# Hybrid block: Fourier mixing, Hyena long convolution, output projection, squared-ReLU MLP

A Trainium2 kernel in Tile, and a series of changes to it. Each change is traced through the code, then its result is given.

The kernel normalises and projects the input, mixes it by a Fourier path and by a Hyena path of FFT long convolutions, projects the result out, and applies a two-layer MLP whose products are arranged as `m1` to `m7`. In `hyena`, eight `Block` objects (two orders times four channel tiles) go through a software pipeline: `first` fills `self.G`, `second` multiplies by the filter spectrum, `inverse` fills `self.V`, `turn` fills `self.W`, and `gate` writes back into `zz`. While block `i` runs `second`, block `i + 1` runs `first`, and the two blocks before it finish their inverse stages and gates. TensorE writes PSUM tiles that all come from `pa`, one tag with `bufs=8`, and ScalarE and VectorE evacuate them. Tile derives the semaphores and slot waits from the tiles each instruction reads and writes.

## The inputs

The reference program's inputs, by name, type and shape:

~~~text
x: float32 [1, 2048, 1024]
g_mix: float32 [1, 1024]
w_in: float32 [1, 1024, 2048]
conv_w: float32 [1, 3, 1536]
conv_b: float32 [1, 1536]
filt_w0: float32 [1, 33, 64]
filt_b0: float32 [1, 64]
filt_w_inner: float32 [1, 2, 64, 64]
filt_b_inner: float32 [1, 2, 64]
filt_freq: float32 [1, 64]
filt_w_out: float32 [1, 64, 2048]
long_d: float32 [1, 2, 512]
g_fourier: float32 [1, 512]
g_hyena: float32 [1, 512]
w_out: float32 [1, 1024, 1024]
g_mlp: float32 [1, 1024]
w_fc1: float32 [1, 1024, 4096]
w_fc2: float32 [1, 4096, 1024]
g_final: float32 [1024]
~~~

## The kernel

This version passes the check below. Parts that the changes do not touch are left out, as marked.

~~~python
import math
from contextlib import ExitStack
import numpy as np
import concourse.bass as bass
import concourse.tile as tile
from concourse import mybir
from concourse._compat import with_exitstack
F32 = mybir.dt.float32
FR = mybir.dt.float32r
BF16 = mybir.dt.bfloat16
AF = mybir.ActivationFunctionType
ALU = mybir.AluOpType
EPS = 1e-5
MAX_DECAY = math.log(1e-2) / 0.3
MIN_DECAY = math.log(1e-2) / 1.5
TAU = 2.0 * math.pi
MAGIC = 1.5 * 2.0**23
TAU_PARTS = (6.28125, 0.0019350051879882812, 3.019916e-07)
PI_IN = 3.1415925
def _tables():
    f32, f64 = np.float32, np.float64
    tau = 2.0 * np.pi
    T = {}
# ... lines 24 to 85 left out
    FF = np.zeros((64, 2, 17, 2, 2, 64), f64)
# ... lines 87 to 91 left out
    R = np.zeros((2, 64, 128), f64)
# ... lines 93 to 102 left out
def _fourier_order():
    order = []
    for b in range(2):
        gs = range(4 * b, 4 * b + 4)
        order += [64 * g + k for g in gs for k in range(1, 32)]
        order += [64 * g + k for c in (gs[:2], gs[2:]) for k in (0, 32) for g in c]
        order += [64 * g + 64 - k for g in gs for k in range(1, 32)]
    return order
P = 128
NT = 16
ORDER = ("m1", "m2", "m6", "m5", "m7", "m3", "m4")
@with_exitstack
def hybrid_block(ctx: ExitStack, tc: tile.TileContext, A, out):
    nc = tc.nc
    DRAM, PSUM = bass.MemoryType.DRAM, bass.MemoryType.PSUM
    dram = ctx.enter_context(tc.tile_pool(name="dram", bufs=1, space=DRAM))
    def scratch(name, shape):
        return dram.tile(shape, F32, tag=name, name=name)
# ... lines 121 to 131 left out
    cpool = ctx.enter_context(tc.tile_pool(name="cpool", bufs=1))
    ps = ctx.enter_context(tc.tile_pool(name="ps", bufs=2, space=PSUM))
    small = ctx.enter_context(tc.tile_pool(name="small", bufs=8))
    def pool(name, side="left"):
        return tc.tile_pool(name=name, bufs=1, side=side, reuse_waits="tile")
    def pa(nm):
        return ps.tile([P, 512], F32, tag="a", name=nm, bufs=8)
    def load(pl, tag, shape, src, bufs=1):
        t = pl.tile(shape, F32, tag=tag, name=tag, bufs=bufs)
        nc.sync.dma_start(t, src)
        return t
    ident = load(cpool, "ident", [P, P], A["ident"])
    gmix = load(cpool, "gmix", [P, 8], A["g_mix"])
    ones = cpool.tile([P, P], F32, tag="ones", name="ones")
    nc.vector.memset(ones, 1.0)
    def split(hi, lo, src, scale=None, eng=None):
        if scale is None:
            nc.scalar.copy(hi, src)
            (eng or nc.vector).tensor_sub(lo, src, hi)
        else:
            nc.scalar.mul(hi, src, scale)
            nc.vector.scalar_tensor_tensor(out=lo, in0=src, scalar=scale, in1=hi, op0=ALU.mult, op1=ALU.subtract)
    def mm3(o, lh, ll, rh, rl, start, stop, more=False):
        nc.tensor.matmul(o, lhsT=lh, rhs=rh, start=start, stop=False, skip_group_check=more)
        nc.tensor.matmul(o, lhsT=lh, rhs=rl, start=False, stop=False, skip_group_check=more)
        nc.tensor.matmul(o, lhsT=ll, rhs=rh, start=False, stop=stop, skip_group_check=more)
    def rsqrt(v, pl, nm, keep=None):
        s, r = (pl.tile(list(v.shape), F32, tag=f"{a}_{nm}", name=f"{a}_{nm}") for a in ("sq", "rc"))
        q = pl.tile(list(v.shape), F32, tag=f"nw_{nm}{keep or ''}", name=f"nw_{nm}", bufs=keep)
# ... lines 161 to 172 left out
    def rms(src, width, junk, nm, keep=None):
        ssq = small.tile([P, 1], F32, tag="ssq", name=f"ssq_{nm}")
        nc.scalar.activation(junk, src, AF.Square, accum_out=ssq)
        v = small.tile([P, 1], F32, tag="var", name=f"v_{nm}")
        nc.vector.tensor_scalar(out=v, in0=ssq, scalar1=1.0 / width, scalar2=EPS, op0=ALU.mult, op1=ALU.add)
        return rsqrt(v, small, "s", keep)
    def transposed(src, nm):
        for b in (0, 4):
            pt = pa(f"pt_{nm}")
            for k in range(4):
                nc.tensor.transpose(pt[:, 128 * k : 128 * k + 128], src[:, 128 * (b + k) : 128 * (b + k) + 128], ident)
            yield b, pt.rearrange("p (k t) -> p k t", k=4)
    x_t = A["x"].rearrange("(p t) d -> p t d", t=NT)
    def fourier_weights(wp):
# ... lines 187 to 189 left out
        for k in range(9):
            if k < 8:
# ... lines 192 to 195 left out
                wt[k] = wp.tile([P, 4, 128], F32, tag="wt", name="wt", bufs=2)
                nc.scalar.copy(wt[k], p.rearrange("p (c d) -> p c d", c=4))
            if k:
# ... lines 199 to 201 left out
                wr = wp.tile([P, 512], F32, tag="wr", name="wr", bufs=2)
# ... lines 203 to 205 left out
    def filter_hidden(fh):
# ... lines 207 to 210 left out
        for half in range(2):
            cur = {}
            for layer in range(3):
                for q in (2 * half, 2 * half + 1):
# ... lines 215 to 218 left out
                    a = fh.tile([P, 512], F32, tag="arg", name="arg", bufs=2)
                    nc.vector.tensor_scalar(out=a, in0=p, scalar1=fb[:, layer : layer + 1], scalar2=fb[:, 3:4], op0=ALU.add, op1=ALU.mult)
                    n = fh.tile([P, 512], F32, tag="turn", name="turn")
# ... lines 222 to 226 left out
                    if layer < 2:
                        cur[q] = fh.tile([P, 512], F32, tag="hid", name="hid", bufs=2)
# ... lines 229 to 231 left out
                    emb = fh.tile([P, 8, P], F32, tag="emb", name="emb", bufs=2)
# ... lines 233 to 239 left out
    def weights_in(wp, sets, stage):
        w = {}
        for h, s in enumerate(sets):
            src = wfd if s < 0 else A["w_in"][:, (1536, 512, 1024)[s] : (1536, 512, 1024)[s] + 512]
            for k in range(8):
                hi, lo = (wp.tile([P, 512], FR, tag=f"{n}{h}{k}", name=f"{n}{h}{k}") for n in ("wh", "wl"))
                pl, tag, bufs = stage[(8 * h + k) % len(stage)]
                if tag != "xt":
                    t = pl.tile([P, 512], F32, tag=tag, name="st", bufs=bufs)
                    nc.sync.dma_start(t, src[128 * k : 128 * k + 128, :])
                elif k % 2 == 0:
                    two = pl.tile([P, 2, 512], F32, tag=tag, name="st2", bufs=bufs)
# ... lines 252 to 261 left out
    def project(ip, fx, cps, sets, uf):
# ... lines 263 to 265 left out
        def fetch(i):
            if uf is None and i < NT:
                t = order[i]
                xts[t] = fx.tile([P, 1024], F32, tag="xt", name="xt", bufs=2)
                for c in (slice(0, 512), slice(512, 1024)) if i == 0 else (slice(0, 1024),):
                    nc.sync.dma_start(xts[t][:, c], x_t[:, t, c])
        def norm(t, xt):
            junk = xt if t == 15 else ip.tile([P, 1024], BF16, tag="junk", name="junk")
            rx[t] = rms(xt, 1024, junk, "x", NT)
        def front(t):
            xh = ip.tile([P, 8, P], FR, tag="xh", name="xh", bufs=2)
            xl = ip.tile([P, 8, P], FR, tag="xl", name="xl", bufs=2)
            xc = ip.tile([P, 8, P], F32, tag="xc", name="xc", bufs=2)
# ... lines 279 to 290 left out
        def convolve(t, h, s, p, r):
            cp, cw = cps[h], cws[s]
            def term(j, tag, bufs):
                m = cp.tile([P, 512], F32, tag=f"{tag}_{h}", name=tag, bufs=bufs)
                nc.vector.scalar_tensor_tensor(out=m, in0=p, scalar=r, in1=cw[:, j, :], op0=ALU.mult, op1=ALU.mult)
                return m
            def neighbour(j, d):
                full = cp.tile([P, 512], F32, tag=f"m2_{h}", name="full")
                nc.scalar.mul(full, p, r)
                m = cp.tile([P, 512], F32, tag=f"nb{j}_{h}", name="nb")
# ... lines 301 to 309 left out
            def finish(acc, m, tt):
                nc.vector.tensor_add(acc, acc, m)
                nc.sync.dma_start(gd[s][:, tt, :], acc)
# ... lines 313 to 338 left out
        for at, (i, h) in enumerate(parts):
# ... lines 340 to 366 left out
            if at % 2:
                yield
    def turned(dst, c, src):
        nc.vector.transpose(dst.rearrange("p c f e -> p c e f")[:, 8 * c : 8 * c + 8], src)
    def fourier(fp, uf, e1f, ffs):
        groups = [(0,)] + [(f, f + 1) for f in range(1, 17, 2)]
        G = fp.tile([P, 128, 32, 2], F32, tag="Gf", name="Gf")
# ... lines 374 to 379 left out
        def rows(i):
            n, p = len(groups[i]), pa("pf2")
            neg = fp.tile([P, 2, P], F32, tag="neg", name="neg", bufs=2)[:, 0:n]
# ... lines 383 to 398 left out
            sb = fp.tile([P, 2, 2, 62], F32, tag="sb", name="sb", bufs=2)[:, 0:n]
            nc.scalar.copy(sb, v[:, :, 132:256].rearrange("p s (c j) -> p s c j", c=2))
            row = fp.tile([P, 2, 388], F32, tag="row", name="row", bufs=2)[:, 0:n]
            def part(c, w):
                return row[:, :, c : c + 2 * w].rearrange("p s (c j) -> p s c j", c=2)
# ... lines 404 to 412 left out
    def filters(ctx, tp, fx, fp, gp, zp, zzs, norms, emb, wo, e1k, f2, dk8, tabs):
        e1h, e1l = (fp.tile([P, P], FR, tag=n, name=n) for n in ("e1h", "e1l"))
        split(e1h, e1l, e1k)
        longd = fp.tile([P, 8], F32, tag="longd", name="longd")
# ... lines 417 to 419 left out
        class Unit:
            def __init__(self, ct, n):
                self.ct, self.n = ct, n
            def generate(self, q):
                if q == 0:
                    i = units.index(self)
                    if i in (1, 4):
                        k = zp.tile([P, 2, 8, 32, 16], FR, tag="zz", name="k")
                        self.k = [k[:, j] for j in range(2)]
                    else:
                        self.k = [(sp if i in (2, 5, 7) else fp).tile([P, 8, 32, 16], FR, tag=n, name=n) for n in ("kh", "kl")]
                    self.acc = fp.tile([P, 4, 128], F32, tag="acc", name="acc", bufs=2)
# ... lines 432 to 442 left out
                k4 = fp.tile([P, 4, 128], F32, tag="kt", name="kt", bufs=2)
                nc.vector.tensor_mul(k4, p.rearrange("p (l c) -> p l c", l=4), dec)
                if q == 0:
                    self.k0 = fp.tile([1, 128], F32, tag="k0", name="k0", bufs=2)
# ... lines 447 to 451 left out
                else:
                    sq = fp.tile([P, 4, 128], F32, tag="sqr", name="sqr", bufs=2)
# ... lines 454 to 458 left out
            def normalise(self):
# ... lines 460 to 462 left out
                v = fp.tile([P, 1], F32, tag="vk", name="vk", bufs=2)
                nc.vector.tensor_scalar(out=v, in0=p[:, 0:1], scalar1=EPS, scalar2=None, op0=ALU.add)
                self.sc = rsqrt(v, fp, "k", 8)
                self.dk = fp.tile([P, 1], F32, tag="dk", name="dk", bufs=2)
                nc.vector.tensor_scalar(out=self.dk, in0=v, scalar1=self.sc, scalar2=longd[:, i : i + 1], op0=ALU.mult, op1=ALU.mult)
                if self.n:
                    both = fp.tile([P, 1], F32, tag="both", name="both", bufs=2)
                    nc.vector.tensor_scalar(out=both, in0=self.sc, scalar1=units[i - 4].sc, scalar2=None, op0=ALU.mult)
                    self.diag = fp.tile([P, 128], F32, tag="diag", name="diag")
                    nc.scalar.mul(self.diag, ident, both)
            def skip(self):
                p = pa("pdk")[0:1, 0:128]
                nc.tensor.matmul(p, lhsT=self.dk, rhs=ident, start=True, stop=False)
                nc.tensor.matmul(p, lhsT=ones[0:1, 0:1], rhs=self.k0, start=False, stop=True)
                hi, lo = (t[0:1, :, 0, :] for t in self.k)
                k0 = p.rearrange("p (c j) -> p c j", c=8)
                nc.scalar.copy(hi, k0)
                nc.vector.tensor_sub(lo, k0, hi)
                if self.n:
                    p = pa("pdiag")
                    nc.tensor.matmul(p[:, 0:128], lhsT=ones, rhs=self.diag, start=True, stop=True)
                    nc.scalar.copy(norms[:, self.ct], p[:, 0:128])
            def scale(self, q, eng):
                z = zzs[0][:, 4 * q : 4 * q + 4, 128 * self.ct : 128 * self.ct + 128]
                eng.tensor_mul(z, z, norms[:, self.ct : self.ct + 1, :].broadcast_to([P, 4, 128]))
            def stage1(self, c):
                if c == 0 and self is units[7]:
                    self.G = fp.tile([P, 64, 32, 2], F32, tag="kh", name="Gk")
                elif c == 0:
                    self.G = gp.tile([P, 64, 32, 2], F32, tag="Gk", name="Gk")
                p = pa("pk1")
                mm3(p, e1h, e1l, self.k[0][:, c], self.k[1][:, c], True, True)
                turned(self.G, c, p.rearrange("p (l c e) -> p c e l", c=8, e=2))
            def stage2(self, q):
                p = pa("pk2")
                for j in range(4):
                    nc.tensor.matmul(p[:, 128 * j : 128 * j + 128], lhsT=f2[:, 4 * q + j, :], rhs=self.G[:, :, 4 * q + j], start=True, stop=True)
                if q % 2 == 0:
                    self.ks = sp.tile([P, 8, 128], F32, tag="ks", name="ks", bufs=3)
                nc.scalar.copy(self.ks[:, 4 * (q % 2) : 4 * (q % 2) + 4, :], p.rearrange("p (f c) -> p f c", f=4))
                if q % 2:
                    dst = kd[self.ct][self.n].rearrange("h p s x -> (p s) h x")[:, :, 512 * q - 512 : 512 * q + 512]
                    nc.sync.dma_start(dst, self.ks.rearrange("p (h f) c -> p h (f c)", h=1).broadcast_to([P, 2, 1024]))
        units = [Unit(ct, n) for n in range(2) for ct in range(4)]
        decs = {}
        def decay(k):
            if k < 32:
                u, q = units[k // 4], 8 * (k % 4)
                pl, tag = (fx, "xt") if k >= 8 and k % 2 else (fp, "dec")
                decs[k] = pl.tile([P, 8, 128], F32, tag=tag, name="dec", bufs=2)
                nc.sync.dma_start(decs[k], A["decay"][u.ct][:, q : q + 8, :])
        for u in units[:2]:
            for q in range(8):
                u.generate(q)
                if u is units[1] and q == 3:
                    units[0].normalise()
                if u is units[1] and q == 7:
                    units[0].skip()
                yield
        sp = ctx.enter_context(pool("spectra", "right"))
        GENERATE = [(3, 5, 7, 7, 9, 11, 13, 15)] * 5 + [(7, 8, 9, 10, 11, 12, 13, 15)]
        LOAD = {(5, 0): 0, (5, 8): 1, (6, 0): 2, (6, 8): 3}
        SCALE = {(6, 5): 0, (6, 6): 1, (6, 8): 2, (6, 9): 3, (6, 10): 4, (6, 11): 5, (7, 10): 6, (7, 12): 7}
        LAST = ((), (), (), (), (), (0, 1, 2), (3, 4, 5), (6, 7))
        for i, u in enumerate(units):
            new = units[i + 1] if i < 7 else None
            def others(step):
                for j in (i, i - 1):
# ... lines 531 to 533 left out
                if (i, step) == (6, 5):
                    tabs.append(tp.tile([P, 32, P], F32, tag="emb", name="f2h"))
                    for f in range(0, 32, 8):
                        nc.sync.dma_start(tabs[0][:, f : f + 8], A["f2"][:, f : f + 8])
                if (i, step) in LOAD:
                    cs = slice(128 * LOAD[i, step], 128 * LOAD[i, step] + 128)
                    if not zzs:
                        zzs.append(zp.tile([P, NT, 512], F32, tag="zz", name="zz"))
                    nc.sync.dma_start(zzs[0][:, :, cs], gd[0][:, :, cs])
                if (i, step) in SCALE:
                    j = SCALE[i, step]
                    units[j // 2].scale(2 * (j % 2), nc.gpsimd)
                    units[j // 2].scale(2 * (j % 2) + 1, nc.vector)
            for c in range(8 if new else 0):
                u.stage1(c)
                if i == 0 and c == 6:
                    new.normalise()
                others(c)
            for q in range(8):
                u.stage2(q)
                if new and q == (2, 5, 5, 5, 5, 5, 4)[i]:
                    new.skip()
                if i == 6:
                    for c in LAST[q]:
                        new.stage1(c)
                if i and new and q == 1:
                    new.normalise()
                others(8 + q)
    def hyena(hp, wp, rp, zz, e1, b1, f2, a2, work):
        def big(nm):
            return (rp if nm == "W" else wp).tile([P, 64, 32, 2], F32, tag=nm, name=nm, bufs=1 if nm == "W" else 2)
        class Block:
            def __init__(self, n, ct):
                self.n, self.ct = n, ct
                self.cs = slice(128 * ct, 128 * ct + 128)
                self.y, self.ahead = {}, {}
            def load(self):
                self.xg = hp.tile([P, NT, 128], F32, tag="xg", name="xg", bufs=2)
                nc.sync.dma_start(self.xg, gd[1 + self.n][:, :, self.cs])
            def spectrum(self, q):
                if self is blocks[7] and q > 3:
                    if q == 4:
                        self.room = rp.tile([P, 4, 2, 4, 128], F32, tag="W", name="ks4")
                    ks = self.room[:, q - 4]
                else:
                    ks = hp.tile([P, 2, 4, 128], F32, tag="ks", name="ks", bufs=4)
                src = kd[self.ct][self.n].rearrange("h p s x -> (h p) s x")[:, :, 512 * q : 512 * q + 512]
                nc.sync.dma_start(ks.rearrange("p s f c -> p s (f c)"), src)
                if q == 0:
                    nc.scalar.copy(ks[64:65, 0, 0, :], ks[64:65, 1, 0, :])
                    for h in (0, 64):
                        nc.gpsimd.memset(ks[h : h + 1, 1, 0, :], 0.0)
                return ks
            def first(self, s):
                if s == 0:
                    self.G, self.z1 = big("G"), {}
                for sp, c in ((0, s), (1, s - 1)):
                    if not 0 <= c < 8:
                        continue
                    p = pa("pz1") if sp == 0 else self.z1[c]
                    h, lo = slice(64 * sp, 64 * sp + 64), 128 * self.ct + 16 * c
                    nc.tensor.matmul(p[:, 256 * sp : 256 * sp + 256], lhsT=e1[h, sp, :], rhs=zz[h, :, lo : lo + 16], start=True, stop=True)
                    if sp == 0:
                        self.z1[c] = p
                        nc.scalar.copy(small.tile([P, 1], F32, tag="ssq", name="z1"), p[:, 0:1])
                if s:
                    turned(self.G, s - 1, self.z1.pop(s - 1).rearrange("p (l c e) -> p c e l", c=8, e=2))
            def second(self, q):
                ks = self.ahead.pop(q) if q in self.ahead else self.spectrum(q)
                p = pa("pz2")
                for j in range(4):
                    nc.tensor.matmul(p[:, 128 * j : 128 * j + 128], lhsT=f2[:, 4 * q + j, :], rhs=self.G[:, :, 4 * q + j], start=True, stop=True)
                p3 = p.rearrange("p (f c) -> p f c", f=4)
                zs = hp.tile([P, 4, 128], F32, tag="zs", name="zs", bufs=4)
                nc.scalar.mul(zs[0:64], p3[64:128], -1.0)
                nc.scalar.copy(zs[64:128], p3[0:64])
                y = hp.tile([P, 4, 128], F32, tag="y", name="y", bufs=5)
                nc.vector.tensor_mul(y, p3, ks[:, 0])
                nc.gpsimd.tensor_mul(zs, zs, ks[:, 1])
                (nc.gpsimd if q in ((0, 1) if self is blocks[7] else (0, 1, 2, 3)) else nc.vector).tensor_add(y, y, zs)
                self.y[q] = y
            def inverse(self, q):
                if q == 0:
                    self.V = big("V")
                p = pa("pv")
                for j in range(4):
                    nc.tensor.matmul(p[:, 128 * j : 128 * j + 128], lhsT=a2[:, 4 * q + j, :], rhs=self.y[q][:, j, :], start=True, stop=True)
                nc.scalar.copy(self.V[:, :, 4 * q : 4 * q + 4].rearrange("p c f e -> p f c e"), p.rearrange("p (f c e) -> p f c e", f=4, e=2))
            def turn(self, c):
                if c == 0:
                    self.W = big("G" if self is blocks[6] else "W")
                turned(self.W, c, self.V.rearrange("p c f e -> p c e f")[:, 8 * c : 8 * c + 8])
            def gate(self, q):
                p = pa("pb")
                for sp in range(2):
                    h = slice(64 * sp, 64 * sp + 64)
                    rows = self.W[:, :, 16 * sp + 4 * q : 16 * sp + 4 * q + 4].rearrange("p c l e -> p l c e")
                    nc.tensor.matmul(p[h], lhsT=b1[:, h], rhs=rows, start=True, stop=True)
                nc.vector.tensor_mul(
                    zz[:, 4 * q : 4 * q + 4, self.cs], p.rearrange("p (t c) -> p t c", t=4), self.xg[:, 4 * q : 4 * q + 4, :]
                )
        LAG = 3
        TURNS = ((0,), (1,), (2, 3), (4, 5), (6, 7))
        LAST = ((0,), (1, 2), (3, 4), (5, 6), (7,))
        FIRSTS = ((0, 1), (2, 3), (4,), (5,), (6,), (7,), (8,), ())
        blocks = [Block(n, ct) for n in range(2) for ct in range(4)]
        for k in range(4):
            blocks[0].ahead[k] = blocks[0].spectrum(k)
            nc.sync.dma_start(a2[:, 8 * k : 8 * k + 8], A["a2"][:, 8 * k : 8 * k + 8])
        for s in range(9):
            blocks[0].first(s)
        for i in range(8):
            cur, old, older, new = (blocks[j] if 0 <= j < 8 else None for j in (i, i - 1, i - 2, i + 1))
            for q in range(8):
                if new and q == 7:
                    new.ahead[0] = new.spectrum(0)
                cur.second(q)
                if older and q == 1:
                    for k in range(4):
                        older.gate(k)
                if old:
                    if q < LAG:
                        old.inverse(8 - LAG + q)
                    else:
                        for c in (TURNS if new else LAST)[q - LAG]:
                            old.turn(c)
                if q >= LAG:
                    cur.inverse(q - LAG)
                if old and q == 3:
                    old.load()
                if i == 7:
# ... lines 665 to 673 left out
                    elif q == 6:
                        cur.load()
                if new:
                    for c in FIRSTS[q]:
                        new.first(c)
        old, older = blocks[7], blocks[6]
        for q in range(8 - LAG, 8):
            old.inverse(q)
# ... lines 682 to 698 left out
    class Out:
        def __init__(self, wp, zp, zz, gy):
            self.wp, self.zp, self.zz, self.gy, self.w, self.begun = wp, zp, zz, gy, [], {}
            self.raw, self.r = {}, {}
        def load(self, hp, k):
            self.raw[k] = hp.tile([P, 2, 4, 128], F32, tag="ks", name="ost", bufs=4).rearrange("p s f c -> p (s f c)")
            nc.sync.dma_start(self.raw[k], A["w_out"][128 * k : 128 * k + 128, :])
        def weights(self, hp, k):
            if k not in self.raw:
                self.load(hp, k)
            if k % 2 == 0:
                n = "GVGV"[k // 2]
                self.pair = self.wp.tile([P, 32, 128], F32, tag=n, name=n, bufs=2).bitcast(FR).rearrange("p (n f) c -> p n (f c)", n=4)
            hi, lo = (self.pair[:, 2 * (k % 2) + j, :] for j in range(2))
            split(hi, lo, self.raw[k], self.gy[:, k : k + 1])
            self.w.append((hi, lo))
        def fourier_rows(self, t, pl, tag, bufs, late=None):
            yf = pl.tile([P, 4, P], F32, tag=tag, name="yf", bufs=bufs)
            if late is not None:
                nc.scalar.copy(yf[:, 0, 0:1], late)
            src = yfd.rearrange("(b q) f c -> q f b c", b=2)
            dst = yf.rearrange("p (b n) c -> p b (n c)", b=2)
            nc.sync.dma_start(dst[0:64], src[:, t, :, 0:256])
            nc.sync.dma_start(dst[64:128], src[:, 16 - t, :, 132:388] if t else src[:, 16, :, 0:256])
            return yf.rearrange("p n c -> p (n c)")
        def parts(self, yn, yh, yl, t=0):
            pt = pa("pt_y")
            for k in range(4):
                nc.tensor.transpose(pt[:, 128 * k : 128 * k + 128], yn[:, 128 * k : 128 * k + 128], turn if t else ident)
            split(yh, yl, pt.rearrange("p (k t) -> p k t", k=4))
            return yh, yl
        def norms(self, hp):
            for t in tokens[0:2]:
                junk = hp.tile([P, 512], BF16, tag="yjunk", name="yjunk")
                self.r[t] = rms(self.zz[:, t, :], 512, junk, "h")
        def multiply(self, p, parts, g, h):
            cols = slice(512 * h, 512 * h + 512)
            for k in range(4):
                w = self.w[4 * g + k]
                mm3(p, parts[0][:, k, :], parts[1][:, k, :], w[0][:, cols], w[1][:, cols], g == 0 and k == 0, g == 1 and k == 3)
        def ahead(self, hp, late):
# ... lines 740 to 743 left out
            for y in rows:
                junk = hp.tile([P, 512], BF16, tag="yjunk", name="yjunk")
                nc.scalar.mul(y, y, rms(y, 512, junk, "f"))
            yield
            for t, yn in zip(tokens, rows):
                fronts.append(self.parts(yn, *(hp.tile([P, 4, P], F32, tag="y", name=n, bufs=5).bitcast(FR) for n in ("yh", "yl")), t))
# ... lines 750 to 756 left out
    def project_out(op, work, rp, b):
# ... lines 758 to 773 left out
        ):
            op.tile(shape, dt, tag=tag, name=tag, bufs=bufs)
        def front(t):
            r = []
            for g in range(2):
                if g == 0 and t in work.begun:
                    r.append(None)
                    continue
                y = work.zz[:, t, :] if g else work.fourier_rows(t, op, "oyf", 2)
                yn = op.tile([P, 512], F32, tag="oyn", name="oyn", bufs=2)
                yh, yl = (op.tile([P, 4, P], FR, tag=n, name=n, bufs=4) for n in ("oyh", "oyl"))
                nc.scalar.mul(yn, y, work.r[t] if g and t in work.r else rms(y, 512, yn, "fh"[g]))
                r.append(work.parts(yn, yh, yl, 0 if g else t))
            return r
        def back(t, f, z):
            xt = op.tile([P, 1024], F32, tag="oxt", name="oxt", bufs=2)
            nc.sync.dma_start(xt, x_t[:, t, :])
            x2 = op.tile([P, 1024], F32, tag="ox2", name="ox2", bufs=2)
# ... lines 792 to 802 left out
        def rows_up(x2, wait=()):
            hm = op.tile([P, 1024], F32, tag="hm", name="hm")
            r = rms(x2, 1024, hm, "m")
            nc.vector.scalar_tensor_tensor(out=hm, in0=x2, scalar=r, in1=gml, op0=ALU.mult, op1=ALU.mult)
            for t in wait:
                nc.scalar.copy(t[:, 0:4:2, 0:1], hm[:, 0:2].rearrange("p (k f) -> p k f", k=2))
            dst = op.tile([P, 8, P], F32, tag="raw", name="raw", bufs=3)
            for b, pt in transposed(hm, "m"):
                nc.scalar.copy(dst[:, b : b + 4], pt)
            return dst
        def combine(blk, j, left, right):
            b11, b21, b12, b22 = left[:, 0:4], left[:, 4:8], right[:, 0:4], right[:, 4:8]
            t1, t2, t3, t4 = (op.tile([P, 4, P], F32, tag="tb", name=n, bufs=4) for n in ("t1", "t2", "t3", "t4"))
            eng = nc.vector if 4 * blk + j == 7 else nc.gpsimd
            eng.tensor_sub(t1, b12, b11)
            eng.tensor_sub(t2, b22, t1)
            eng.tensor_sub(t3, b22, b12)
            eng.tensor_sub(t4, b21, t2)
            for n, src in {"m1": b11, "m2": b21, "m3": b22, "m4": t4, "m5": t1, "m6": t2, "m7": t3}.items():
                nc.sync.dma_start(bd[blk][n][:, :, 128 * j : 128 * j + 128], src)
        fronts, old, left = [front(t) for t in tokens[0:3]], None, None
        early = {}
        for i in range(NT + 1):
            if i == 11:
                wa, wb = fc1_weights(rp, 0, 0, old[:, 0:1])
                a11, a12 = wa[:, 0:4], wa[:, 4:8]
                sums = [op.tile([P, 4, P], F32, tag=f"es{j}", name=f"es{j}") for j in range(2)] + [a11, a12]
                for n, src in (("m1", a11), ("m2", a12), ("m5", sums[0]), ("m6", sums[1])):
                    if n == "m5":
                        fc1_sums(nc.gpsimd, wa, wb, sums)
                    early[n] = [op.tile([P, 4, P], FR, tag=f"ea{h}{n}", name=f"ea{h}{n}") for h in "hl"]
                    split(*early[n], src, None, nc.gpsimd)
            if i == 15:
                zf = work.zp.tile([P, NT, 512], FR, tag="zz", name="zf")
# ... lines 837 to 841 left out
            else:
# ... lines 843 to 847 left out
                for n, tag, src in (("m1", "oyn", following[0][:, 0:4]), ("m2", "oyf", following[0][:, 4:8])):
                    ahead[n] = [op.tile([P, 4, P], FR, tag=tag, name=f"eb{h}{n}", bufs=2) for h in "hl"]
                    split(*ahead[n], src)
                for n, tag in (("m5", "G"), ("m6", "V"), ("m3", "G"), ("m7", "V")):
                    t = work.wp.tile([P, 32, 128], F32, tag=tag, name=f"b{n}", bufs=2).bitcast(FR).rearrange("p (n f) c -> p n (f c)", n=8)
# ... lines 853 to 880 left out
    def fc1_weights(rp, f, pair, late=None):
        r = []
        for j, i in enumerate((f, f + 16)):
            t = rp[:, 2 * pair + j, :].rearrange("p (k f) -> p k f", k=8)
            if late is not None:
                nc.scalar.copy(t[:, 0, 0:1], late)
            nc.sync.dma_start(t, w1v[:, :, 128 * i : 128 * i + 128])
            r.append(t)
        return r
    def fc1_load(b, blk, n):
        nc.sync.dma_start(b[n][1].bitcast(F32), bd[blk][n])
    def fc1_split(b, n, eng=None):
        hi, lo = b[n]
        for k in (slice(0, 2), slice(2, 4)):
            split(hi[:, k], lo[:, k], lo[:, k].bitcast(F32), None, eng)
    def fc1_tokens(b, blk, n):
        fc1_load(b, blk, n)
        fc1_split(b, n)
    def fc1_product(p, a, b, start):
        for k in range(4):
            mm3(p, a[0][:, k, :], a[1][:, k, :], b[0][:, k, :], b[1][:, k, :], start and k == 0, k == 3, not start)
    def fc1_sums(eng, wa, wb, s):
        a11, a12, a21, a22 = wa[:, 0:4], wa[:, 4:8], wb[:, 0:4], wb[:, 4:8]
        eng.tensor_add(s[0], a21, a22)
        eng.tensor_sub(s[1], s[0], a11)
        eng.tensor_sub(s[2], a11, a21)
        eng.tensor_sub(s[3], a12, s[1])
    def fc1_activate(c, p, other, queue, f, n):
# ... lines 909 to 912 left out
        if f < 31:
            if other is not None:
                nc.scalar.activation(c, c, AF.Relu)
            nc.scalar.square(c, c)
# ... lines 917 to 920 left out
    def fc1_store(c, queue, f, n):
        blk, f = divmod(f, 16)
        queue.dma_start(ad[blk][n][f], c)
    w2v = A["w_fc2"].rearrange("(f p) d -> p f d", p=P)
    left, right = slice(0, 512), slice(512, 1024)
    def fc2_rows(blk, n, g):
        f, f2 = slice(2 * g, 2 * g + 2), slice(2 * g + 16, 2 * g + 18)
        b = {
            "m1": w2v[:, f, left],
            "m2": w2v[:, f2, left],
            "m3": w2v[:, f2, right],
            "m4": td[:, f, 2],
            "m5": td[:, f, 0],
            "m6": td[:, f, 3],
            "m7": td[:, f, 1],
        }
        return ad[blk][n][f].rearrange("f p t -> p f t"), b[n]
    def fc2_product(p, j, a, b, start):
        tk = slice(128 * j, 128 * j + 128)
        for g in range(2):
            mm3(p, a[0][:, g, tk], a[1][:, g, tk], b[0][:, g, :], b[1][:, g, :], start and g == 0, g == 1, not start)
    def fc1(mp, rp, zp, b, first, following, begun):
        def weights(wa, wb, step):
            a = {}
            a11, a12, a22 = wa[:, 0:4], wa[:, 4:8], wb[:, 4:8]
            def put(n, src, eng=None):
                a[n] = [mp.tile([P, 4, P], FR, tag=f"a{h}", name=f"a{h}{n}", bufs=9) for h in "hl"]
                split(*a[n], src, None, eng)
            if step == 0:
                s = None, None, a11, a12
            else:
                if step > 1:
                    put("m1", a11)
                    put("m2", a12, nc.gpsimd)
                s = [mp.tile([P, 4, P], F32, tag="sa", name=f"s{j}", bufs=4) for j in range(4)]
# ... lines 956 to 962 left out
        def keep(p, nm, i):
            t = mp.tile([P, 512], F32, tag="keep", name=nm, bufs=4)
            with tc.high_priority(offset=400 if i in (0, 15, 16, 17) else 0):
                nc.scalar.copy(t, p)
            return t
        def activate(f, half, h, p, other):
            c = mp.tile([P, 512], F32, tag="c", name="c", bufs=11)
            n = {(0, 0): "m1", (1, 0): "m2", (1, 1): "m4"}.get((half, h))
            fc1_activate(c, p, other, nc.sync if f < 30 else nc.scalar, f, n)
            acts[f, half, h] = c
        def sums(f):
            a11, a12, a21, a22 = (acts.pop((f, *k)) for k in ((0, 0), (1, 0), (0, 1), (1, 1)))
            s1, s2, s4 = (mp.tile([P, 512], F32, tag="c", name=n, bufs=11) for n in ("s1", "s2", "s4"))
            nc.vector.tensor_add(s1, a21, a22)
            nc.vector.tensor_sub(s2, s1, a11)
            nc.vector.tensor_sub(a21, a11, a21)
            nc.vector.tensor_sub(s4, a12, s2)
            for n, t in (("m6", s2), ("m5", s1), ("m3", s4), ("m7", a21)):
                fc1_store(t, nc.sync if f < 30 else nc.scalar, f, n)
        acts = {}
        mp.tile([P, 512], F32, tag="c", name="c", bufs=11)
        mp.tile([P, 512], F32, tag="keep", name="keep", bufs=4)
        for h in "hl":
            mp.tile([P, 4, P], FR, tag=f"a{h}", name=f"a{h}", bufs=9)
        mp.tile([P, 4, P], F32, tag="sa", name="sa", bufs=4)
        b["m4"] = [mp.tile([P, 4, 512], FR, tag=f"b{h}m4", name=f"b{h}m4") for h in "hl"]
        with tc.high_priority(offset=700):
            fc1_load(b, 0, "m4")
            old, nxt = None, weights(*first, 0)
        with tc.high_priority(offset=200):
            for n in ("m7", "m4", "m3"):
                fc1_split(b, n)
        acts[0, 0, 0] = mp.tile([P, 512], F32, tag="c", name="c0", bufs=11)
        nc.sync.dma_start(acts[0, 0, 0], ad[0]["m1"][0])
        for i in range(33):
            def use(p, a, n, start, step):
                if n in a:
                    fc1_product(p, a[n], b[n], start)
                if step == 15:
                    fc1_tokens(b, 1, n)
            if i < 32:
                a = nxt
                if i < 31:
                    nxt = weights(*(fc1_weights(rp, (i + 1) % 16, 1 - i % 2) if i else following), i + 1)
                pu, pm = (pa("p1u"), pa("p1m")) if i > 1 else begun[3 * i : 3 * i + 2]
                use(pu, a, "m1", True, i)
                if i:
                    m1 = keep(pu, "km1", i)
# ... lines 1011 to 1013 left out
            if i < 32:
                use(pm, a, "m2", True, i)
                if i:
                    activate(i, 0, 0, pm, m1)
            if old:
                use(old["v"], old["a"], "m3", False, i - 1)
                activate(i - 1, 0, 1, old["v"], old["u2"])
                sums(i - 1)
            if i < 32:
                use(pu, a, "m6", False, i)
                u2 = keep(pu, "ku2", i)
                pv = pa("p1v") if i else begun[2]
                use(pv, a, "m5", True, i)
                use(pu, a, "m7", False, i)
                u3 = keep(pu, "ku3", i)
                activate(i, 1, 1, pv, u3)
                old = {"u": pu, "v": pv, "a": a, "u2": u2}
        zf = zp.tile([P, 8, 2, 512], FR, tag="zz", name="zf")
        fc2_begun = {}
        for i, n in enumerate(("m1", "m2")):
            parts = []
            for j, v in enumerate(fc2_rows(0, n, 0)):
# ... lines 1036 to 1038 left out
                split(*parts[j], t)
            fc2_begun[n] = [pa("p2" + "um"[i]) for _ in range(4)]
            for j, p in enumerate(fc2_begun[n]):
                fc2_product(p, j, *parts, True)
        return fc2_begun
    def fc2(mp, blk, gfin, begun):
        out_t = out.rearrange("(p t) d -> p t d", t=NT)
        todo = {
            "m1": ("u", True, (0, 0)),
            "m2": ("m", True, (0, 0)),
            "m6": ("u", False, (0, 1)),
            "m5": ("v", True, (1, 1)),
            "m3": ("v", False, (0, 1)),
            "m7": ("u", False, (1, 1)),
# ... lines 1053 to 1055 left out
        if begun:
            steps = [(0, n, e) for e in range(2) for n in ("m1", "m2")] + steps[4:]
        held, raws, parts, acc = {}, {}, {}, {}
        def fetch(k):
            if k < len(steps) and not (begun and k < 2):
                g, n, e = steps[k]
                raws[k] = [load(mp, tag, [P, 2, 512], v, bufs) for (tag, bufs), v in zip((("ra", 10), ("rb", 11)), fc2_rows(blk, n, 2 * g + e))]
        def prepare(k):
            if k in raws:
                parts[k] = []
                for side, t in zip("ab", raws.pop(k)):
                    hl = [mp.tile([P, 2, 512], FR, tag="q", name=f"q{side}{h}{steps[k][1]}", bufs=16) for h in "hl"]
                    split(*hl, t)
                    parts[k].append(hl)
        def residual(t0):
            for t in range(t0, t0 + 4):
                acc[t] = load(mp, "acc", [P, 1024], x2d[:, 8 * blk + t, :], 12)
        junk = mp.tile([P, 1024], BF16, tag="mjunk", name="mjunk")
        def finish(i):
            t = acc[i]
            r = rms(t, 1024, junk, "o")
            nc.vector.scalar_tensor_tensor(out=t, in0=t, scalar=r, in1=gfin, op0=ALU.mult, op1=ALU.mult)
            nc.sync.dma_start(out_t[:, 8 * blk + i, :], t)
        ssq = {}
        def squares(i, c):
            s = small.tile([P, 1], F32, tag="ssq", name="ssq_l")
            nc.scalar.activation(junk[:, c], acc[i][:, c], AF.Square, accum_out=s)
            nc.gpsimd.tensor_mul(acc[i][:, c], acc[i][:, c], gfin[:, c])
            return s
        def finish_last(i):
            s, v = squares(i, left), small.tile([P, 1], F32, tag="var", name="v_l")
            nc.vector.tensor_add(s, s, ssq[i])
            nc.vector.tensor_scalar(out=v, in0=s, scalar1=1.0 / 1024, scalar2=EPS, op0=ALU.mult, op1=ALU.add)
            r = rsqrt(v, small, "s")
            for c, queue in ((right, nc.scalar), (left, nc.sync)):
                t = acc[i][:, c]
                if queue is nc.scalar:
                    nc.scalar.mul(t, t, r)
                else:
                    nc.vector.tensor_scalar(out=t, in0=t, scalar1=r, scalar2=None, op0=ALU.mult)
                queue.dma_start(out_t[:, 8 * blk + i, c], t)
        def use(k, j):
            g, n, e = steps[k]
            bank, start, (rows, cols) = todo[n]
            if k in parts:
                if start and e == 0:
                    held[bank, j] = pa(f"p2{bank}")
                fc2_product(held[bank, j], j, *parts[k], start and e == 0)
            else:
                held[bank, j] = begun[n][j]
            if e == 0:
                return
            i = j + 4 * rows
            t = acc[i][:, 512 * cols : 512 * cols + 512]
            nc.vector.tensor_add(t, t, held[bank, j])
            if g == 3 and blk == 1 and i in (6, 7):
                if n == "m7":
                    ssq[i] = squares(i, right)
                elif n == "m4":
                    finish_last(i)
            elif g == 3 and n in ("m3", "m4"):
                finish(i)
        AHEAD = 8
# ... lines 1119 to 1142 left out
    def run(*steps):
        live = list(steps)
        while live:
            live = [g for g in live if next(g, live) is not live]
    fxs = ctx.enter_context(ExitStack())
    fx = fxs.enter_context(pool("fx"))
    with pool("ip") as ip, pool("cp1") as cp1:
# ... lines 1150 to 1153 left out
        uf = zp.tile([P, NT, 512], F32, tag="zz", name="uf")
# ... lines 1155 to 1172 left out
        def tables():
# ... lines 1174 to 1177 left out
            got.append(cpool.tile([8, 128], F32, tag="dk8", name="dk8"))
            for n in range(2):
                nc.sync.dma_start(got[-1][4 * n : 4 * n + 4, :], A["long_d"].rearrange("a (c n) j -> n (a c) j", n=2)[n])
            f2, emb = (pl.tile([P, 32, P], F32, tag=n, name=n) for pl, n in ((tp, "f2"), (tp, "emb")))
# ... lines 1182 to 1191 left out
            for f in (1, 5, 9, 11, 13, 15):
# ... lines 1193 to 1197 left out
                t = fx.tile([P, n, 2, P], F32, tag="xt" if n > 2 else "st", name="ff", bufs=6 - n)
# ... lines 1199 to 1206 left out
    norms = early.enter_context(pool("norms", "right")).tile([P, 4, 128], F32, tag="norms", name="norms")
# ... lines 1208 to 1222 left out
    with pool("raws") as rp:
        with pool("wts") as wp:
# ... lines 1225 to 1228 left out
            raws = rp.tile([P, 32, 128], F32, tag="W", name="W").rearrange("p (n f) c -> p n (f c)", n=4)
# ... lines 1230 to 1235 left out
    with pool("fc2") as mp:
        mp.tile([P, 2, 512], F32, tag="ra", name="ra", bufs=10)
        mp.tile([P, 2, 512], F32, tag="rb", name="rb", bufs=11)
        mp.tile([P, 2, 512], FR, tag="q", name="q", bufs=16)
        mp.tile([P, 1024], BF16, tag="mjunk", name="mjunk")
        mp.tile([P, 1024], F32, tag="gfin", name="gfin")
        mp.tile([P, 1024], F32, tag="acc", name="acc", bufs=12)
# ... lines 1243 to 1245 left out
def kernel(**inputs):
# ... lines 1247 to 1274 left out
    for name, a in arrays.items():
        a = np.ascontiguousarray(a)
        feed[f"in_{name}"] = a
        A[name] = nc.dram_tensor(f"in_{name}", a.shape, mybir.dt.from_np(a.dtype), kind="ExternalInput").ap()
    out = nc.dram_tensor("out_0", (2048, 1024), F32, kind="ExternalOutput").ap()
# ... lines 1280 to 1284 left out
~~~

## The check

Each version is built for the chip and then run in the instruction-level simulator with its race detector on. The run must end, and the outputs must be finite and agree with the reference within bounds. A version can fail by a data race (a PSUM bank conflict among them), a semaphore race, a deadlock, NaN or inf, wrong values, a read of memory that it has not written, or a refusal by the build. The simulator fills memory that was never written with NaN and refuses most reads of bytes that still belong to an earlier tile. Tile gives a tile its slot at its first write; tiles of one tag take their slots in the order in which the code first writes them, while other ready work may be reordered; a deadlock over slots is found when the kernel is built.

## Change 1, to the kernel above

~~~diff
--- before.py
+++ after.py
@@ -640,8 +640,8 @@
         for k in range(4):
             blocks[0].ahead[k] = blocks[0].spectrum(k)
             nc.sync.dma_start(a2[:, 8 * k : 8 * k + 8], A["a2"][:, 8 * k : 8 * k + 8])
-        for s in range(9):
-            blocks[0].first(s)
+        for c in range(8):
+            blocks[0].first(c)
         for i in range(8):
             cur, old, older, new = (blocks[j] if 0 <= j < 8 else None for j in (i, i - 1, i - 2, i + 1))
             for q in range(8):
~~~

The change starts block 0's first stage with a loop over `range(8)` in place of `range(9)`, calling `blocks[0].first` with 0 to 7. Two things are to be checked: whether all eight column groups of block 0's `self.G` are written by `turned` before `second` reads them, and whether every `pz1` tile kept in `self.z1` receives both halves and is popped.

`first(s)` handles `((0, s), (1, s - 1))`, and `turned(self.G, s - 1, ...)` runs only under `if s:`. With 0 to 7 passed, `turned` receives groups 0 to 6, which is seven calls. Each writes `[:, 8 * c : 8 * c + 8]` of the 64 columns, so columns 0 to 55 of block 0's `self.G` are written. Columns 56 to 63 have no writer: the main loop calls `new.first` only on `blocks[i + 1]`, so block 0 gets no further step.

The `pz1` tile of group 7 gets its `sp` 0 half, columns 0 to 255, in step 7 and is stored in `self.z1[7]`. The `sp` 1 half and the pop belong to `s` equal to 8, so neither happens. The tile's last accessor is the copy of `p[:, 0:1]`, so its bank is released and nothing blocks on it.

At `i` 0 and `q` 0, `cur.second(q)` takes `rhs=self.G[:, :, 4 * q + j]`, which spans all 64 columns. Its first matmul, `j` 0, reads columns 56 to 63, bytes that this tile never wrote and that an earlier tile of the memory still owns.

Verdict: it reads memory that it has not written, or goes out of bounds.

Result: the version read memory that it had not written, or went out of bounds.

~~~text
RuntimeError: Attempt to read data for sbuf tensor G_5734 (id: 855) accessed memory that's potentially conflicting with
  - Gk_5584 (line 490, id: 844)
~~~

## Change 2, to the kernel above

This one passes the check and is taken as given; a later change starts from it.

~~~diff
--- before.py
+++ after.py
@@ -584,6 +584,14 @@
                     for h in (0, 64):
                         nc.gpsimd.memset(ks[h : h + 1, 1, 0, :], 0.0)
                 return ks
+            def first_whole(self, c):
+                if c == 0:
+                    self.G = big("G")
+                p = pa("pz1")
+                lo = 128 * self.ct + 16 * c
+                for sp in range(2):
+                    nc.tensor.matmul(p[:, 256 * sp : 256 * sp + 256], lhsT=e1[:, sp, :], rhs=zz[:, :, lo : lo + 16], start=True, stop=True)
+                turned(self.G, c, p.rearrange("p (l c e) -> p c e l", c=8, e=2))
             def first(self, s):
                 if s == 0:
                     self.G, self.z1 = big("G"), {}
@@ -635,19 +643,21 @@
         LAG = 3
         TURNS = ((0,), (1,), (2, 3), (4, 5), (6, 7))
         LAST = ((0,), (1, 2), (3, 4), (5, 6), (7,))
-        FIRSTS = ((0, 1), (2, 3), (4,), (5,), (6,), (7,), (8,), ())
+        FIRSTS = ((0,), (2,), (4,), (5,), (6,), (7,), (8,), ())
         blocks = [Block(n, ct) for n in range(2) for ct in range(4)]
         for k in range(4):
             blocks[0].ahead[k] = blocks[0].spectrum(k)
             nc.sync.dma_start(a2[:, 8 * k : 8 * k + 8], A["a2"][:, 8 * k : 8 * k + 8])
-        for s in range(9):
-            blocks[0].first(s)
+        for c in range(8):
+            blocks[0].first_whole(c)
         for i in range(8):
             cur, old, older, new = (blocks[j] if 0 <= j < 8 else None for j in (i, i - 1, i - 2, i + 1))
             for q in range(8):
                 if new and q == 7:
                     new.ahead[0] = new.spectrum(0)
                 cur.second(q)
+                if new and q in (1, 2):
+                    new.first(2 * q - 1)
                 if older and q == 1:
                     for k in range(4):
                         older.gate(k)
~~~

## Change 3, to the kernel above

~~~diff
--- before.py
+++ after.py
@@ -635,7 +635,7 @@
         LAG = 3
         TURNS = ((0,), (1,), (2, 3), (4, 5), (6, 7))
         LAST = ((0,), (1, 2), (3, 4), (5, 6), (7,))
-        FIRSTS = ((0, 1), (2, 3), (4,), (5,), (6,), (7,), (8,), ())
+        FIRSTS = ((0, 1), (2, 3), (4,), (5,), (6,), (7,), (), ())
         blocks = [Block(n, ct) for n in range(2) for ct in range(4)]
         for k in range(4):
             blocks[0].ahead[k] = blocks[0].spectrum(k)
~~~

The change empties the seventh entry of `FIRSTS`, so the main loop calls `new.first` with 0 to 7 for every block after block 0. Two things are to be checked: whether the `pz1` tile stored as `self.z1[7]` gets its `sp` 1 half and is popped, and whether `self.G` of blocks 1 to 7 is fully written before `second` reads it.

Reading the entries of `FIRSTS` in order now gives steps 0, 1, 2, 3, 4, 5, 6, 7. In step 7, `(0, s)` allocates the `pz1` tile of group 7, writes columns 0 to 255 and stores it in `self.z1[7]`, while `(1, s - 1)` completes group 6. The `sp` 1 half of group 7 needs `s - 1` equal to 7, so it is never computed and the entry is never popped. Its bank is still released after its last accessor, the copy of `p[:, 0:1]`, so no later `pa` tile starves.

`turned` is called with `s - 1`, here 0 to 6, and writes eight columns per call. In blocks 1 to 7, `self.G[:, 0:56]` is therefore written and `self.G[:, 56:64]` is not. Block 0 still runs `range(9)` and is complete.

Block 1's `G` is first written while block 0's is still being read by `second`, so it takes the other of the two slots of its tag. At `i` 1 and `q` 0, the first matmul of `second` reads `self.G[:, :, 0]` over all 64 columns. The last eight are bytes that block 1 never wrote and that still belong to an earlier occupant.

Verdict: it reads memory that it has not written, or goes out of bounds.

Result: the version read memory that it had not written, or went out of bounds.

~~~text
RuntimeError: Attempt to read data for sbuf tensor G_5795 (id: 866) accessed memory that's potentially conflicting with
  - kl_5017 (line 430, id: 766)
~~~

## Change 4, on top of change 2

~~~diff
--- before.py
+++ after.py
@@ -643,21 +643,19 @@
         LAG = 3
         TURNS = ((0,), (1,), (2, 3), (4, 5), (6, 7))
         LAST = ((0,), (1, 2), (3, 4), (5, 6), (7,))
-        FIRSTS = ((0,), (2,), (4,), (5,), (6,), (7,), (8,), ())
+        FIRSTS = ((0, 1), (2, 3), (4,), (5,), (6,), (7,), (8,), ())
         blocks = [Block(n, ct) for n in range(2) for ct in range(4)]
         for k in range(4):
             blocks[0].ahead[k] = blocks[0].spectrum(k)
             nc.sync.dma_start(a2[:, 8 * k : 8 * k + 8], A["a2"][:, 8 * k : 8 * k + 8])
-        for c in range(8):
-            blocks[0].first_whole(c)
+        for s in range(9):
+            blocks[0].first(s)
         for i in range(8):
             cur, old, older, new = (blocks[j] if 0 <= j < 8 else None for j in (i, i - 1, i - 2, i + 1))
             for q in range(8):
                 if new and q == 7:
                     new.ahead[0] = new.spectrum(0)
                 cur.second(q)
-                if new and q in (1, 2):
-                    new.first(2 * q - 1)
                 if older and q == 1:
                     for k in range(4):
                         older.gate(k)
~~~

The change returns block 0 to `first` over `range(9)`, restores paired steps in `FIRSTS`, removes the extra `new.first` call, and leaves `first_whole` uncalled. Two things are to be checked: whether every block runs steps 0 to 8 once in order, completing `self.G` before `second`, and whether `pz1` tiles held in `self.z1` between steps leave enough `pa` slots for the intervening `gate` and `inverse` tiles.

Block 0 runs `first` with 0 to 8. Later blocks read 0, 1, 2, 3, 4, 5, 6, 7, 8 off `FIRSTS`, all in iteration `i`, ahead of their own `second` in iteration `i + 1`. Steps 1 to 8 call `turned` with groups 0 to 7, eight columns each, so all 64 columns of `self.G` are written. In each tile the `sp` 1 matmul has `start=True`; the Trainium skill's PSUM page says this clears written bits and not data, so columns 0 to 255 survive. The uncalled `first_whole` emits nothing.

`pa` has 8 slots. Between steps `self.z1` holds one tile, and inside a step two, because step `s` allocates group `s` before it completes group `s - 1`. At `q` 1 at most one `pz2`, four `pb` and one `pv` come in between. Each is drained by its own readers: the `zs` and `y` operations, the `zz` multiply, the copy into `self.V`. None of these waits for a later `first`. While `new` exists, at most four `y` tiles are live against `bufs=5`, so `pz2` drains too. Six slots keep turning over, and the circle never closes.

Verdict: it passes the check.

Result: the version passed the check.
